# A change to a kernel

A Trainium2 kernel in raw Bass. Each change is traced through the code before it is run; then its result is given, and at the end why.

## The inputs

From the reference program:

~~~python
D_MODEL = 1024
BATCH = 1
SEQ = 1024
DEPTH = 1
DEC_BATCH = 8
DEC_SEQ = 4
PAST_LEN = 1024
PAGE_SIZE = 128
MIX_WIDTH = D_MODEL
GLA_WIDTH = MIX_WIDTH // 2
GLA_HEADS = 4
GLA_DV = GLA_WIDTH // GLA_HEADS
GLA_DK = GLA_DV // 2
GLA_KEY = GLA_HEADS * GLA_DK
GLA_GATE_RANK = 16
GLA_GATE_TAU = 16.0
GLA_CHUNK = 64
DSA_WIDTH = MIX_WIDTH - GLA_WIDTH
DSA_HEADS = 8
DSA_HEAD_DIM = DSA_WIDTH // DSA_HEADS
DSA_KV_HEADS = 2
DSA_KV_WIDTH = DSA_KV_HEADS * DSA_HEAD_DIM
IDX_HEADS = 4
IDX_DIM = 64
TOPK_MAX = 256
Q_BLOCK = 128
N_GROUPS = 4
EXPERTS_PER_GROUP = 4
N_EXPERTS = N_GROUPS * EXPERTS_PER_GROUP
TOP_K_IN_GROUP = 2
D_EXPERT = 256
EPS = 1e-6
IN_SIZES = (GLA_KEY, GLA_KEY, GLA_WIDTH, GLA_GATE_RANK, GLA_WIDTH,
            DSA_WIDTH, DSA_KV_WIDTH, DSA_KV_WIDTH, IDX_HEADS * IDX_DIM, IDX_DIM, IDX_HEADS)
IN_TOTAL = sum(IN_SIZES)
kernel_name = "hymba_gla_dsa_hmoe_adaln_step"
_gather_rows = jax.vmap(lambda a, i: a[i])
~~~

The reference program's inputs, by name, type and shape:

~~~text
x_prompt: float32 [1, 1024, 1024]
x_sample: float32 [8, 4, 1024]
cache_k: float32 [1, 80, 128, 2, 64]
cache_v: float32 [1, 80, 128, 2, 64]
cache_idx_k: float32 [1, 80, 128, 64]
state_gla: float32 [1, 8, 4, 64, 128]
page_table: int32 [8, 8]
c_prompt: float32 [1, 1024]
c_sample: float32 [8, 1024]
w_ada: float32 [1, 1024, 6144]
b_ada: float32 [1, 6144]
norm1_g: float32 [1, 1024]
w_in: float32 [1, 1024, 2644]
w_gla_gate2: float32 [1, 16, 256]
b_gla_gate: float32 [1, 256]
gla_norm_g: float32 [1, 128]
w_out: float32 [1, 1024, 1024]
norm2_g: float32 [1, 1024]
w_route_group: float32 [1, 1024, 4]
b_route_group: float32 [1, 4]
w_route_expert: float32 [1, 1024, 16]
b_route_expert: float32 [1, 16]
w_exp_gate: float32 [1, 16, 1024, 256]
w_exp_up: float32 [1, 16, 1024, 256]
w_exp_down: float32 [1, 16, 256, 1024]
final_norm_g: float32 [1024]
~~~

## The kernel

This version passes the check below. Parts that the changes do not touch are left out, as marked.

~~~python
from contextlib import ExitStack
import numpy as np
import concourse.bass as bass
from concourse import mybir
F32 = mybir.dt.float32
F16 = mybir.dt.float16
BF16 = mybir.dt.bfloat16
U16 = mybir.dt.uint16
I32 = mybir.dt.int32
ALU = mybir.AluOpType
ACT = mybir.ActivationFunctionType
AX = mybir.AxisListType
P = 128
D = 1024
KT = D // P
SEQ = 1024
NSEQ = 8
DT = 4
NS = NSEQ * DT
NT = SEQ // P
TILES = NT + 1
TOK = SEQ + NS
PAGES = 8
PAST = PAGES * P
LS = PAST + NS
# ... lines 26 to 31 left out
HD = 64
GQ = 4
TOPK = 256
# ... lines 35 to 37 left out
BLOCKS = (2 * TOK - NE) // BLK + NE
# ... lines 39 to 43 left out
BIG = 1e30
# ... lines 45 to 49 left out
HIGH_BITS, LOW_BITS = 15, 16
# ... lines 51 to 56 left out
def constants():
    s, t = np.arange(P)[:, None], np.arange(P)[None, :]
    n = np.arange(NS)
    same = n[:, None] // DT == n[None, :] // DT
    block_start = BLK * np.array([STREAM * (2 * (j % 2) + half) + j // 2 for half in range(2) for j in range(STEPS)])
    parts = {
        "ident": (s == t),
        "s_le_t": (s <= t),
        "future": BIG * (t > s),
        "s_lt_t": (s < t),
        "ones": np.ones((P, P)),
        "samp_rows": np.concatenate([(s == DT * (4 * half + t // 32) + t % DT) for half in range(2)], axis=1),
        "sel4": (s % NS == np.arange(NS)[None, :]),
        "samp_s_le_t": np.pad(same & (n[:, None] <= n[None, :]), ((0, P - NS), (0, 0))),
        "samp_hidden": np.pad(BIG * ~(same & (n[None, :] <= n[:, None])), ((0, P - NS), (0, 0))),
        "seq_row": np.pad(n[:, None] // DT == np.arange(NSEQ)[None, :], ((0, P - NS), (0, 0))),
        "inter_rows": np.concatenate([(s % 32 < 2 * DT) & (s % 32 // DT == half) & (n[None, :] == DT * (4 * of_set + s // 32) + s % DT)
# ... lines 74 to 76 left out
        "token_no": (P * np.arange(TILES)[None, :] + s) * (P * np.arange(TILES)[None, :] + s < TOK),
# ... lines 78 to 107 left out
INDEX_JOBS = [(i, s0, min(512, P * (i + 1) - s0)) for i in range(TOPK // P, NT) for s0 in range(0, P * (i + 1), 512)]
class Own:
    def __init__(self, engine, sem):
        self.engine, self.sem, self.n = engine, sem, 0
    def did(self, instruction):
        instruction.then_inc(self.sem, 1)
        self.n += 1
        return self.n
    def wait(self, n=None):
        self.engine.wait_ge(self.sem, self.n if n is None else n)
def hybrid_decoder_step(nc, place, a, a_out):
    jobs, first_gla, first_gr, first_dq = projections()
    n_jobs = len(jobs)
    job_of = {j: n for n, j in enumerate(jobs)}
    first_gqk = job_of["gqk_part", 0, 0]
    n_gqk = job_of["gv", 0, 0] - first_gqk
    m_dram = nc.dram_tensor("adaln_rows", (1 + NSEQ, 6 * D), F32, kind="Internal").ap()
    h2_dram = nc.dram_tensor("h2_rows", (TOK, D), F32, kind="Internal").ap()
    y_of_slot = nc.dram_tensor("y_of_slot", (SLOTS, D), F32, kind="Internal").ap()
    with ExitStack() as ctx:
        def sb(name, shape, dt=F32):
            return ctx.enter_context(nc.sbuf_tensor(name, shape, dt))
        def sem(name):
            return ctx.enter_context(nc.semaphore(name))
# ... lines 132 to 135 left out
        def K(name, r=P):
            at, w = place[name]
            return const[0:r, at:at + w]
# ... lines 139 to 151 left out
        marks = sb("marks", [P, 2, LS], U16)
        REP, HT, W, KS, G = 0, 7168, 15616, 23808, 38208
# ... lines 154 to 168 left out
        h_t = at(HT, KT, TOK)
# ... lines 170 to 173 left out
        dk_t = at(KS + 2304, TOK)
        ik_t = at(KS + 3360, TOK)
        iq_t = at(KS + 4416, 2, TOK)
        ik_rows = at(KS + 6528, TILES, HD)
        glr_t = at(KS + 7104, TOK)
# ... lines 179 to 183 left out
        score = [at(mask_at[i], P * (i + 1)) for i in range(NT)] + [at(mask_at[NT], LS)]
# ... lines 185 to 198 left out
        gq_t = at(G, 2, TOK)
        gk_t = at(G + 2112, 2, TOK)
        b_t = at(G + 4224, 2, TOK)
        gv = at(G + 6336, TILES, GW)
        tmp_t = at(REP + 4096, 2, TOK)
        reset16 = mem[:, REP + 6208:REP + 6208 + TOK // 2].bitcast(F16)
        attn_g = at(REP, 2, H_GLA, P)
        k_rows = at(REP + 1024, 2, 2, P)
# ... lines 207 to 260 left out
        s_top = sem("s_topk_steps")
# ... lines 262 to 264 left out
        q_own = at(REP + 4096, NSEQ, 2, 32)
        inter_rows = at(KS + 7104, 2, 2 * DV)
        k_own = at(REP + 4608, NSEQ, 2 * P, r=NS)
        state_in = at(G + 4224, NSEQ, 2, DV)
        dq_t = at(G, GQ, TOK)
        mix_t = at(HT, KT, TOK)
# ... lines 271 to 304 left out
        def at16(offset, *shape):
            n = int(np.prod(shape))
            v = at(offset, (n + 1) // 2).bitcast(F16)[:, 0:n]
# ... lines 308 to 357 left out
        top_t = sb("top_t", [P, 7], I32)
        top_try = sb("top_try", [P, 7], I32)
        top_keep = sb("top_keep", [P, 7], I32)
        top_keep_f = sb("top_keep_f", [P, 7])
        top_low = sb("top_low", [P, 7])
        top_try_low = sb("top_try_low", [P, 7])
        top_count = sb("top_count", [P, 7])
        top_want = sb("top_want", [P, 7])
        top_sign = sb("top_sign", [P, 7])
        top_cut = sb("top_cut", [P, 7])
# ... lines 368 to 375 left out
        s_mix_g_t = sem("s_mix_g_t")
# ... lines 377 to 383 left out
        s_experts_known = sem("s_experts_known")
        s_h2_turned = sem("s_h2_turned")
        s_h2 = sem("s_h2")
        s_gate_up = sem("s_gate_up")
        s_down = sem("s_down")
        s_y_ready = sem("s_y_ready")
# ... lines 390 to 395 stand in the diff
        s_state = sem("s_state")
        s_states_out = sem("s_states_out")
        s_state_samp = sem("s_state_samp")
        s_mix_g = sem("s_mix_g")
        s_rep2_loaded = sem("s_rep2_loaded")
# ... lines 401 to 415 left out
        s_masks = sem("s_masks")
# ... lines 417 to 469 left out
        turns = [(k, slot, b) for k, (pair, n) in enumerate(groups) for slot in range(2) for b in range(pair[slot] + 1)]
# ... lines 471 to 480 left out
        TOP_STEPS = HIGH_BITS * (TILES - 2 + 5) + 1 + LOW_BITS * (TILES - 2 + 4)
# ... lines 482 to 489 left out
        def load_pages(engine, b, found, name, to, loaded):
            cache = a[name][0]
            for p, page in enumerate(found[b]):
# ... lines 493 to 496 left out
        def _(sp):
# ... lines 498 to 503 left out
            def load_ada(n_pass, ring, between=lambda k: None):
                at_c = slice(n_pass * ADA_W, (n_pass + 1) * ADA_W)
                for k in range(KT + 1):
                    between(k)
                    n = n_pass * (KT + 1) + k
# ... lines 509 to 553 left out
            sp.wait_ge(s_top, TOP_STEPS)
# ... lines 555 to 568 left out
            sp.wait_ge(s_mix_g_t, TILES)
# ... lines 570 to 580 left out
            def load_gate_up(j, half, e, needed):
                for n, name in enumerate(("w_exp_gate", "w_exp_up")):
# ... lines 583 to 622 left out
        def _(pool):
            own = Own(pool, s_own_pool)
            def rep_rows(dst, chunk, loaded):
                c = slice(chunk * D, (chunk + 1) * D)
                pool.dma_start(dst[:, 0, :], m_dram[0:1, c].to_broadcast([P, D])).then_inc(loaded, 16)
                for t in range(DT):
                    pool.dma_start(dst[t:NS:DT, 1, :], m_dram[1:1 + NSEQ, c]).then_inc(loaded, 16)
# ... lines 630 to 638 left out
            for half in range(2):
                of_rows = lambda x: x.rearrange("p (q h t) -> p q h t", q=4, t=DT)[:, :, 0:GQ, :]
                own.did(pool.tensor_tensor(of_rows(iw_spread[:, half, :]), of_rows(K("samp_rows", NS)[:, half * P:(half + 1) * P]),
                                           iw[0:NS, NT, :].unsqueeze(1).unsqueeze(3).to_broadcast([NS, 4, GQ, DT]), ALU.mult))
# ... lines 643 to 655 left out
            own.did(pool.memset(reset16[:, 0:SEQ:P], 0.0))
            own.did(pool.memset(reset16[:, SEQ:TOK:DT], 0.0))
            own.did(pool.memset(score[1][:, 0:P], 0.0))
            own.did(pool.tensor_copy(score[0], K("future")))
            own.did(pool.tensor_copy(score[1][:, P:2 * P], K("future")))
# ... lines 661 to 665 left out
                    pool.dma_start(m_dram[:, n * ADA_W + c * ADA_C:n * ADA_W + (c + 1) * ADA_C],
                                   ada_m1[QUAD * c:QUAD * c + 1 + NSEQ, :]).then_inc(s_ada_stored[n - 1], 16)
            pool.memset(state[:, :, :], 0.0).then_inc(s_pool_prepared, 1)
            pool.wait_ge(s_gate_dve, GQ_READY)
            own.did(pool.memset(q_own[:, :, :, :], 0.0))
            own.wait()
# ... lines 672 to 683 stand in the diff
                pool.dma_start(a_out["gla_state_prompt"][0, 0, 2 * j:2 * j + 2].rearrange("a k v -> (a k) v"), state[:, j, :]).then_inc(s_states_out, 16)
            pool.wait_ge(s_state_samp, 1)
            for j in range(2):
                pool.dma_start(a_out["gla_state_sample"][0, :, 2 * j:2 * j + 2].rearrange("b a k v -> (a k) b v"), state_in[:, :, j, :]).then_inc(s_states_out, 16)
            pool.wait_ge(s_proj, job_of["gr", NT, 0] + 1)
            load_pages(nc.gpsimd, RING - 1, found, "cache_k", near_pages, s_kp)
            pool.wait_ge(s_top, TOP_STEPS)
# ... lines 691 to 696 left out
            for n in range(2):
                for g in range(GQ):
                    head = (n * GQ + g) * DT
                    last = pool.tensor_copy(dq_samp[n * HD:(n + 1) * HD, :, head:head + DT],
                                            dq_t[n * HD:(n + 1) * HD, g, SEQ:TOK].rearrange("p (b t) -> p b t", t=DT))
            last.then_inc(s_dq_samp, 1)
# ... lines 703 to 714 left out
            pool.tensor_copy(lt16, K("s_lt_t"))
            pool.tensor_copy(ones16, K("ones"))
            pool.tensor_copy(place16, K("place_no"))
            pool.tensor_copy(block16, K("block_start"))
            pool.tensor_copy(token16, K("token_no")).then_inc(s_pool_prepared, 1)
# ... lines 720 to 744 left out
            for i in range(TILES):
                r = rows(i)
                for n, y in enumerate((y_a, y_b)):
# ... lines 748 to 752 left out
        def _(pe):
            ident = K("ident")
# ... lines 755 to 762 left out
            def ada_products(ring, n_pass, k):
                n = n_pass * (KT + 1) + k
                slot = n % len(ring)
                pe.wait_ge(s_ada[slot], 16 * (n // len(ring) + 1))
                for c in range(4):
                    w = ring[slot][0:P if k < KT else 1, c * ADA_C:(c + 1) * ADA_C]
                    x = c_t[:, k, :] if k < KT else K("ones", 1)[:, 0:QUAD]
                    mm = pe.matmul(psum[QUAD * c:QUAD * (c + 1), ADA_BANK[n_pass], :], x, w, start=(k == 0), stop=(k == KT))
# ... lines 771 to 787 left out
            def project(n):
# ... lines 789 to 801 left out
                if kind in ("gv", "gr") and i == NT:
                    pe.wait_ge(s_evac, job_of[f"{kind}_part", 0, 0] + 1)
                    mm = pe.matmul(bank[0:NS, :], K("sel4"), samp_part, start=True, stop=True)
                elif kind in ("gqk", "dq") and c == 2:
                    pe.wait_ge(s_evac, job_of[f"{kind}_part", 0, 0] + 1)
                    mm = pe.matmul(bank[:, 0:NS], samp_part[:, i * P:(i + 1) * P], K("sel4"), start=True, stop=True)
                elif kind.endswith("_part"):
# ... lines 809 to 813 left out
                    for k in range(KT):
                        g = slice(QUAD * (k % 4), QUAD * (k % 4) + QUAD)
                        mm = pe.matmul(bank[g, :], h_t[:, k, SEQ:TOK], w[:, k, :], start=(k < 4), stop=(k >= 4))
                elif kind in ("tm_dsa", "gv", "gr"):
                    parts = {"tm_dsa": [(w_dsa, 0, 256, 0), (w_dsa, C_IK - C_DKV, HD + GQ, 256)],
                             "gv": [(w_slot[1], 0, 512, 0)], "gr": [(w_slot[0], 0, 512, 0)]}[kind]
                    for w, c0, width, to in parts:
                        for k in range(KT):
                            mm = pe.matmul(bank[0:rows(i), to:to + width], h_t[:, k, cols(i)], w[:, k, c0:c0 + width],
                                           start=(k == 0), stop=(k == KT - 1))
                elif kind == "iq_samp":
                    for k in range(KT):
                        mm = pe.matmul(bank[0:NS, 0:GQ * HD], h_t[:, k, SEQ:TOK], w_dsa[:, k, C_IQ - C_DKV:C_IK - C_DKV],
# ... lines 827 to 866 left out
            def index_job(job):
                i, s0, width = INDEX_JOBS[job]
                for h in range(GQ):
# ... lines 870 to 873 left out
                    pe.matmul(psum[:, 4 + h, 0:width], iq_t[half, h // 2, cols(i)], ik_t[half, s0:s0 + width],
# ... lines 875 to 883 left out
            def own_logits():
                pe.wait_ge(s_ixs_relu, IQ_TURNED)
                for of_set in range(2):
                    mm = pe.matmul(psum[:, 3, (2 + of_set) * NS:(3 + of_set) * NS],
                                   iq_own[0:HD, SET * of_set:SET * (of_set + 1), :].rearrange("p b r -> p (b r)"), ik_t[0:HD, SEQ:TOK],
# ... lines 889 to 924 left out
            for c, (t0, n_t) in enumerate(TOKEN_CHUNKS):
                for of_set in range(2):
                    mm = pe.matmul(psum[0:NS, (4, 5, 7)[c], 0:n_t], iw_set[:, of_set, :], relu_samp[:, of_set, t0:t0 + n_t],
                                   start=(of_set == 0), stop=(of_set == 1))
            mm.then_inc(s_ixs_sum, 1)
            slices = [(n_pass, k) for n_pass in (1, 2) for k in range(KT + 1)]
            for n in range(first_gla, first_gqk):
# ... lines 932 to 938 stand in the diff
            pe.wait_ge(s_ada_m, 3)
            pe.wait_ge(s_score, NT - 2 + 1)
            half_of = lambda h: slice(DK * (h % 2), DK * (h % 2) + DK)
            pe.wait_ge(s_gate_dve, GK_READY)
            pe.wait_ge(s_gate_dve, GQ_READY)
            for c in range(TILES):
# ... lines 945 to 947 left out
                for h in HEADS_BY_HALF:
                    if h == 1:
                        own.wait()
                    mm = pe.matmul(psum[0:r, 2 + c % 2, h * r:(h + 1) * r], gk_t[half_of(h), h // 2, at_c], gq_t[half_of(h), h // 2, at_c],
# ... lines 952 to 955 left out
                if c >= 1:
                    pe.wait_ge(s_gla_k_kept, c)
# ... lines 958 to 961 left out
                if ("dq", c - GQ, 0) in job_of and c - GQ >= 0:
                    project(job_of["dq", c - GQ, 0])
                if c == NT - 1:
                    project(job_of["gr_part", 0, 0])
                pe.wait_ge(s_attn_masked, c + 1)
                if c < NT:
                    pe.wait_ge(s_state_mid, c + 1)
                else:
                    pe.wait_ge(s_own_rows, 1)
                    pe.wait_ge(s_st_in, 32)
                    for of_set in range(2):
                        for j in range(2):
                            for b in range(4 * of_set, 4 * of_set + 4):
                                mm = pe.matmul(psum[32 * (b % 4):32 * (b % 4) + 32, 3, (of_set * 2 + j) * DV:(of_set * 2 + j + 1) * DV],
                                               q_own[:, b, j, :], state_in[:, b, j, :], start=True, stop=True)
                    mm.then_inc(s_inter, 1)
                if c >= 2:
                    pe.wait_ge(s_o_kept, c - 1)
                if c < NT:
                    for h in HEADS_BY_HALF:
# ... lines 982 to 985 left out
                        mm = pe.matmul(o, gq_t[half_of(h), h // 2, at_c], state_mid[half_of(h), h // 2, :], start=False, stop=True)
                        if h == 2:
                            own.did(mm)
                else:
                    pe.wait_ge(s_inter_kept, 1)
                    o = psum[0:r, 5 + c % 2, :]
                    for half in range(2):
                        for of_set in range(2):
                            of_rows = K("inter_rows")[:, (of_set * 2 + half) * NS:(of_set * 2 + half + 1) * NS]
# ... lines 995 to 1000 left out
                if c < NT:
                    pe.wait_ge(s_gla_k_kept, c + 1)
                    if c >= 1:
                        pe.wait_ge(s_state, c)
                    for h in range(H_GLA):
                        mm = pe.matmul(psum[half_of(h), 7, (h // 2) * DV:(h // 2 + 1) * DV], k_rows[:, c % 2, h // 2, half_of(h)],
                                       gv[:, c, h * DV:(h + 1) * DV], start=True, stop=True)
                    mm.then_inc(s_kv, 1)
# ... lines 1009 to 1014 stand in the diff
                        for h in range(H_GLA):
                            o = (b % 2) * 2 * DV + (h // 2) * DV
                            mm = pe.matmul(psum[half_of(h), bank, o:o + DV], k_own[:, b, (h // 2) * P + (h % 2) * DK:(h // 2) * P + (h % 2) * DK + DK],
                                           gv[0:NS, NT, h * DV:(h + 1) * DV], start=True, stop=True)
                    mm.then_inc(s_kv, 1)
# ... lines 1020 to 1054 left out
            def turn_mix_g(i):
                r = rows(i)
                pe.wait_ge(s_mix_g, i + 1)
                if i >= 2:
                    pe.wait_ge(s_mix_g_t, i - 1)
                for k in range(4):
# ... lines 1061 to 1070 stand in the diff
                    pe.matmul(psum[:, 4 + 2 * half + c, :], visible, score[NT][0:NS, c * 512:(c + 1) * 512], start=False, stop=True)
# ... lines 1072 to 1077 stand in the diff
                    t = pe.transpose(psum[:, 4 + 2 * half + p // 4, (p % 4) * P:(p % 4 + 1) * P], p_samp[:, half, p * P:(p + 1) * P], ident)
                t = pe.transpose(psum[0:NS, 2 + half, 0:P], p_samp[:, half, PAST:LS], ident)
                t.then_inc(s_p_samp_turned, 1)
            def score_pair(u):
                i, g, _, _ = unit_of(u)
                _, slot, second, _ = units[u]
# ... lines 1084 to 1130 left out
            def out_products():
                pe.wait_ge(s_row_min, len(units))
                pe.wait_ge(s_w_out_loaded, 48)
                for c in range(2):
                    for k in range(KT):
                        g = slice(QUAD * (k % 4), QUAD * (k % 4) + QUAD)
                        mm = pe.matmul(psum[g, 2 + c, :], mix_t[:, k, SEQ:TOK], w_out[:, k, c * 512:(c + 1) * 512], start=(k < 4), stop=(k >= 4))
                mm.then_inc(s_out_part, 1)
            for m, (k, slot, b) in enumerate(turns):
# ... lines 1140 to 1153 left out
            def out_project(i):
# ... lines 1155 to 1159 left out
                for c in range(2):
                    if i == NT:
                        mm = pe.matmul(psum[0:r, 2 * (i % 2) + c, :], K("sel4"), out_part[:, c, :], start=True, stop=True)
# ... lines 1163 to 1267 left out
        def _(act):
# ... lines 1269 to 1277 left out
            def keep_ada(n_pass, m):
                act.wait_ge(s_ada_used, (n_pass + 1) * (KT + 1))
                if n_pass == 2:
                    act.wait_ge(s_ada_stored[0], 64)
                act.activation(m, psum[:, (2, 2, 3)[n_pass], :], copy).then_inc(s_ada_m, 1)
            act.wait_ge(s_const, 48)
            act.wait_ge(s_ss, 2)
            for g in range(TILES // 3):
# ... lines 1286 to 1291 left out
                own.did(act.activation(rstd[:, at_g], ss[:, at_g], ACT.Ln, scale=1.0 / D, bias=K("eps")))
# ... lines 1293 to 1297 left out
            for k in range(MOD_DVE, KT):
                last = act.activation(h_t[:, k, 0:SEQ], h_t[:, k, 0:SEQ], ACT.Identity, scale=gain1_t[:, k, 0:1], bias=shift1_t[:, k, 0:1])
            last.then_inc(s_h_t, 1)
            def keep(n):
# ... lines 1302 to 1317 left out
                elif kind == "gqk":
                    if i < 2:
                        k = act.activation(gq_t[:, i, t0:t0 + n_t], bank[:, 0:n_t], copy, scale=DK ** -0.5)
# ... lines 1321 to 1349 left out
            def relu_job(job):
                i, s0, width = INDEX_JOBS[job]
                for h in range(GQ):
# ... lines 1353 to 1356 left out
                    act.activation(relu_out[:, h, 0:width], psum[:, 4 + h, 0:width], ACT.Relu, scale=HD ** -0.5).then_inc(s_relu, 1)
            def keep_queries():
                act.wait_ge(s_ixs, IQ_TURNED)
                act.activation(iw_set, psum[:, 3, 0:2 * NS].rearrange("p (s t) -> p s t", s=2), copy)
                for h in range(GQ):
                    kept = act.activation(iq_own[:, :, h * DT:(h + 1) * DT], psum[:, 2, h * NS:(h + 1) * NS].rearrange("p (b t) -> p b t", b=NSEQ), copy)
# ... lines 1363 to 1392 left out
            act.activation(tmp_t, tmp_t, ACT.Ln, bias=K("one")).then_inc(s_gate_act, 1)
# ... lines 1394 to 1396 left out
            sums = tmp_t[:, :, 0:SEQ].rearrange("p j (c t) -> p j c t", t=P)
            act.activation(e_mid, sums[:, :, :, P // 2 - 1], ACT.Exp, scale=1 / TAU)
            act.activation(e_last, sums[:, :, :, P - 1], ACT.Exp, scale=1 / TAU)
            act.activation(e_seq, tmp_t[:, :, SEQ + DT - 1:TOK:DT], ACT.Exp, scale=1 / TAU)
# ... lines 1401 to 1415 left out
            def rstd_gla(i):
                r = rows(i)
                own.wait(squared[i])
                act.activation(rstd_g[0:r, i, :], ss_g[0:r, i, :], ACT.Sqrt, scale=1.0 / DV, bias=K("eps", r)).then_inc(s_rstd_g, 1)
            for c in range(TILES):
# ... lines 1421 to 1424 left out
                act.activation(k_rows[0:r, c % 2, :, :], psum[0:r, 4, 0:2 * P].rearrange("p (j k) -> p j k", j=2), copy).then_inc(s_gla_k_kept, 1)
# ... lines 1426 to 1436 left out
                    own.wait(squared[-1])
                for h in range(H_GLA):
                    n = own.did(act.activation(squares[0:r, h * DV:(h + 1) * DV], psum[0:r, 5 + c % 2, h * DV:(h + 1) * DV], ACT.Square, accum_out=ss_g[0:r, c, h:h + 1]))
                squared.append(n)
                act.activation(gv[0:r, c, :], psum[0:r, 5 + c % 2, :], copy).then_inc(s_o_kept, 1)
                if c >= 1:
                    rstd_gla(c - 1)
            rstd_gla(TILES - 1)
            act.wait_ge(s_own_rows, 1)
            for n in range(first_dq, n_jobs):
                keep(n)
            act.wait_ge(s_proj, n_jobs)
            for b in range(NSEQ):
                act.wait_ge(s_k_pages_turned, b + 1)
                if b >= SET:
                    act.wait_ge(s_k_seq_used, 1)
                turned = psum[:, 0:2, :] if b % 2 else psum[:, 2:4, :]
                act.activation(k_seq_t[:, b % SET, :].rearrange("p (c n) -> p c n", c=2), turned, copy).then_inc(s_k_seq_t, 1)
            def keep_mix_g(i):
                r = rows(i)
                act.wait_ge(s_mix_g_turned, i + 1)
# ... lines 1458 to 1471 stand in the diff
                act.wait_ge(s_p_samp_turned, half + 1)
                act.activation(p_samp_t[:, half, 0:PAGES, :].rearrange("p (c k) r -> p c (k r)", c=2), psum[:, 4 + 2 * half:6 + 2 * half, :], copy)
                act.activation(p_samp_t[0:NS, half, PAGES, :], psum[0:NS, 2 + half, 0:P], copy).then_inc(s_p_samp_t, 1)
            act.wait_ge(s_p_inv, 1)
            for half in range(2):
                act.wait_ge(s_o_samp, half + 1)
                act.activation(o_samp[:, half, :], psum[:, 4 + 2 * half, 0:P], copy, scale=p_sum[:, 2 * half:2 * half + 1]).then_inc(s_o_samp_rows, 1)
            for half in range(2):
                act.wait_ge(s_v_pages_used, half + 1)
                for n in range(2):
                    of_head = psum[n * HD:(n + 1) * HD, 5 + 2 * half, 0:P].rearrange("p (b n g t) -> p n g b t", b=SET, n=2, g=GQ)[:, n]
                    at_tokens = slice(SEQ + half * SET * DT, SEQ + (half + 1) * SET * DT)
                    for g in range(GQ):
                        kept = act.activation(mix_t[n * HD:(n + 1) * HD, 4 + g, at_tokens].rearrange("p (b t) -> p b t", t=DT), of_head[:, g], copy)
# ... lines 1486 to 1503 left out
            o_after = {GROUP_BLOCKS * k + (pair[0] if slot == 0 else GROUP_BLOCKS - 1) + KEPT_AFTER: (k, slot)
                       for k, (pair, n) in enumerate(groups) for slot in range(2)}
            for u in range(PER_GROUP):
                exponent(u)
            for m, (k, slot, b) in enumerate(turns):
# ... lines 1509 to 1520 left out
            def square2(i):
# ... lines 1522 to 1525 left out
                act.activation(rstd[0:r, i:i + 1], ss[0:r, i:i + 1], ACT.Sqrt, scale=1.0 / D, bias=K("eps", r)).then_inc(s_rstd2, 1)
# ... lines 1527 to 1570 left out
            for i in range(TILES):
# ... lines 1572 to 1575 left out
                act.activation(y_rstd[0:r, i:i + 1], y_ss[0:r, i:i + 1], ACT.Sqrt, scale=1.0 / D, bias=K("eps", r)).then_inc(s_y_rstd, 1)
        @block.vector
        def _(dve):
# ... lines 1579 to 1606 left out
            for k in range(MOD_DVE):
                last = own.did(dve.tensor_scalar(h_t[:, k, 0:SEQ], h_t[:, k, 0:SEQ], gain1_t[:, k, 0:1], shift1_t[:, k, 0:1], ALU.mult, ALU.add))
            samp = h_t[:, :, SEQ:TOK].rearrange("p k (s t) -> p k s t", t=DT)
            of_seq = lambda m: m[:, :, 1:].unsqueeze(3).to_broadcast([P, KT, NSEQ, DT])
# ... lines 1611 to 1614 left out
            for job, (i, s0, width) in enumerate(INDEX_JOBS):
                to = score[i][:, s0:s0 + width]
                for h in range(GQ):
# ... lines 1618 to 1620 left out
                    x, w = relu_out[:, h, 0:width], iw[:, i, h:h + 1]
# ... lines 1622 to 1627 left out
                if s0 + width == P * (i + 1):
                    dve.wait_ge(s_ix_sum, n)
                    dve.tensor_tensor(score[i][:, i * P:], score[i][:, i * P:], K("future"), ALU.subtract).then_inc(s_score, 1)
            rowsets = [(i, P, P * (i + 1)) for i in range(2, NT)] + [(NT, NS, LS)]
            n_sets = len(rowsets)
            def count_above(cuts, compare, sets=range(n_sets)):
                start = own.n
                for step, j in enumerate(sets):
                    i, r, width = rowsets[j]
                    if step >= 2:
                        own.wait(start + step - 1)
                    own.did(dve.tensor_scalar(marks[0:r, j % 2, 0:width].bitcast(F16), score[i][0:r, 0:width], cuts[j], None,
                                              compare, ALU.add, accum_out=top_count[0:r, j:j + 1]))
            def choose_sign(sets):
                some = slice(sets[0], sets[-1] + 1)
                own.wait()
                count_above([0.0] * n_sets, ALU.is_ge, sets)
                own.wait()
                own.did(dve.tensor_scalar(top_sign[:, some], top_count[:, some], float(TOPK), None, ALU.is_ge))
                own.wait()
                for j in sets:
                    width = rowsets[j][2]
                    own.did(dve.tensor_scalar(top_want[:, j:j + 1], top_sign[:, j:j + 1], float(TOPK - (width - TOPK + 1)),
                                              float(width - TOPK + 1), ALU.mult, ALU.add))
                own.wait()
                own.did(dve.tensor_scalar(top_sign[:, some], top_sign[:, some], 2.0, -1.0, ALU.mult, ALU.add))
                own.wait()
                for j in sets:
                    i, r, width = rowsets[j]
                    own.did(dve.tensor_scalar(score[i][0:r, 0:width], score[i][0:r, 0:width], top_sign[0:r, j:j + 1], None, ALU.mult))
            own.did(dve.memset(top_count[:, :], 0.0))
            own.did(dve.memset(top_t[:, :], 0))
            dve.wait_ge(s_score, NT - 2)
            choose_sign(range(n_sets - 1))
            dve.wait_ge(s_ixs_sum, 1)
            own.did(dve.tensor_copy(score[NT][0:NS, 0:512], psum[0:NS, 4, :]))
            own.did(dve.tensor_copy(score[NT][0:NS, 512:PAST], psum[0:NS, 5, :]))
            dve.tensor_tensor(score[NT][0:NS, PAST:LS], psum[0:NS, 7, 0:NS], K("samp_hidden", NS), ALU.subtract).then_inc(s_score, 1)
            dve.wait_ge(s_score, NT - 2 + 1)
            choose_sign(range(n_sets - 1, n_sets))
            own.wait()
            high = [halves[0:r, width_before[i]:width_before[i] + width].bitcast(BF16) for i, r, width in rowsets]
            low = [halves[0:r, width_before[i]:width_before[i] + width] for i, r, width in rowsets]
            for j, (i, r, width) in enumerate(rowsets):
                own.did(dve.tensor_copy(high[j], score[i][0:r, 0:width].bitcast(BF16)[:, 1:2 * width:2]))
            own.wait()
            def count_halves(base, values, cuts):
                for j, (i, r, width) in enumerate(rowsets):
                    if j >= 2:
                        dve.wait_ge(s_top, base + j - 1)
                    dve.tensor_scalar(marks[0:r, j % 2, 0:width].bitcast(values[j].dtype), values[j], cuts[0:r, j:j + 1], None,
                                      ALU.is_ge, ALU.add, accum_out=top_count[0:r, j:j + 1]).then_inc(s_top, 1)
            steps = n_sets + 5
            dve.tensor_copy(top_try[:, :], top_t[:, :]).then_inc(s_top, 1)
            def seek_high(first, last):
                with dve.Fori(first, last) as bit:
                    dve.wait_ge(s_top, bit * steps + 1)
                    dve.tensor_tensor(top_try[:, :], top_t[:, :], bits[:, bass.ds(bit, 1)].to_broadcast([P, n_sets]), ALU.bitwise_or).then_inc(s_top, 1)
                    dve.wait_ge(s_top, bit * steps + 2)
                    count_halves(bit * steps + 2, high, top_try[:, :].bitcast(F32))
                    dve.wait_ge(s_top, bit * steps + 2 + n_sets)
                    dve.tensor_tensor(top_keep_f[:, :], top_count[:, :], top_want[:, :], ALU.is_ge).then_inc(s_top, 1)
                    dve.wait_ge(s_top, bit * steps + 3 + n_sets)
                    dve.tensor_scalar(top_keep[:, :], top_keep_f[:, :], -1.0, None, ALU.mult).then_inc(s_top, 1)
                    dve.wait_ge(s_top, bit * steps + 4 + n_sets)
                    dve.tensor_tensor(top_try[:, :], top_try[:, :], top_keep[:, :], ALU.bitwise_and).then_inc(s_top, 1)
                    dve.wait_ge(s_top, bit * steps + 5 + n_sets)
                    dve.tensor_tensor(top_t[:, :], top_t[:, :], top_try[:, :], ALU.bitwise_or).then_inc(s_top, 1)
            def centre_gates():
# ... lines 1697 to 1704 left out
                sums = tmp_t[:, :, 0:SEQ].rearrange("p j (c t) -> p j c t", t=P)
                mid, end = sums[:, :, :, P // 2 - 1], sums[:, :, :, P - 1]
                dve.tensor_tensor(e_rest, end, mid, ALU.subtract).then_inc(s_gate_dve, 1)
                for j in range(2):
                    n = own.did(dve.tensor_tensor(b_t[:, j, 0:SEQ].rearrange("p (c t) -> p c t", t=P), sums[:, j],
                                                  mid[:, j].unsqueeze(2).to_broadcast([P, NT, P]), ALU.subtract))
                n = own.did(dve.tensor_copy(b_t[:, :, SEQ:TOK], tmp_t[:, :, SEQ:TOK]))
# ... lines 1712 to 1718 left out
            dve.wait_ge(s_top, HIGH_BITS * steps + 1)
            for j, (i, r, width) in enumerate(rowsets):
                cut = top_t[0:r, j:j + 1].bitcast(F32)
                own_low = score[i][0:r, 0:width].bitcast(U16)[:, 0:2 * width:2]
                mark = marks[0:r, j % 2, 0:width]
# ... lines 1724 to 1727 left out
                own.did(dve.scalar_tensor_tensor(mark, high[j], cut, own_low, ALU.is_equal, ALU.mult))
                own.wait()
                own.did(dve.tensor_scalar(low[j], high[j], cut, 65535.0, ALU.is_gt, ALU.mult))
                own.wait()
                joined.append(own.did(dve.tensor_tensor(low[j], low[j], mark, ALU.add)))
            own.did(dve.memset(top_low[:, :], 0.0))
            own.wait()
            base = HIGH_BITS * steps + 1
            low_steps = n_sets + 4
            assert TOP_STEPS == LOW_BITS * low_steps + base
            def seek_low(first, last):
                with dve.Fori(first, last) as bit:
                    low_bit = K("low_bits")[:, bass.ds(bit, 1)].to_broadcast([P, n_sets])
                    at_0 = bit * low_steps + base
                    dve.wait_ge(s_top, at_0)
                    dve.tensor_tensor(top_try_low[:, :], top_low[:, :], low_bit, ALU.add).then_inc(s_top, 1)
                    dve.wait_ge(s_top, at_0 + 1)
                    count_halves(at_0 + 1, low, top_try_low[:, :])
                    dve.wait_ge(s_top, at_0 + 1 + n_sets)
                    dve.tensor_tensor(top_keep_f[:, :], top_count[:, :], top_want[:, :], ALU.is_ge).then_inc(s_top, 1)
                    dve.wait_ge(s_top, at_0 + 2 + n_sets)
                    dve.tensor_tensor(top_keep_f[:, :], top_keep_f[:, :], low_bit, ALU.mult).then_inc(s_top, 1)
                    dve.wait_ge(s_top, at_0 + 3 + n_sets)
                    dve.tensor_tensor(top_low[:, :], top_low[:, :], top_keep_f[:, :], ALU.add).then_inc(s_top, 1)
            dve.wait_ge(s_evac, first_gqk + n_gqk)
            dve.wait_ge(s_gate_act, EXP_Q)
            dve.tensor_tensor(gq_t, gq_t, tmp_t, ALU.mult).then_inc(s_gate_dve, 1)
# ... lines 1755 to 1757 left out
            def mix_gla(i):
                r = rows(i)
                o = gv[0:r, i, :].rearrange("p (h v) -> p h v", h=H_GLA)
                dve.wait_ge(s_rstd_g, i + 1)
                own.wait(own.did(dve.reciprocal(rstd_g[0:r, i, :], rstd_g[0:r, i, :])))
                dve.wait_ge(s_evac, job_of["gr", i, 0] + 1)
                for h in range(H_GLA):
# ... lines 1765 to 1770 stand in the diff
                dve.wait_ge(s_attn, c + 1)
                if c >= 2:
                    dve.wait_ge(s_o, c - 1)
                if c < NT:
                    dve.tensor_tensor(attn_g[:, c % 2, :, :], psum[:, 2 + c % 2, :].rearrange("p (h t) -> p h t", h=H_GLA),
                                      K("s_le_t").unsqueeze(1).to_broadcast([P, H_GLA, P]), ALU.mult).then_inc(s_attn_masked, 1)
                    if c >= 1:
                        dve.wait_ge(s_o, c)
                        dve.wait_ge(s_state, c)
                    dve.tensor_tensor(state_mid, state, spread(e_mid[:, :, c], DV), ALU.mult).then_inc(s_state_mid, 1)
                else:
# ... lines 1782 to 1787 stand in the diff
                if c < NT:
                    n = own.did(dve.tensor_tensor(state_new, psum[:, 7, 0:2 * DV].rearrange("p (j v) -> p j v", j=2), spread(e_rest[:, :, c], DV), ALU.mult))
                    n = own.did(dve.tensor_tensor(state, state, spread(e_last[:, :, c], DV), ALU.mult))
                    own.wait(n)
                    dve.tensor_tensor(state, state, state_new, ALU.add).then_inc(s_state, 1)
                    if c >= 1:
                        mix_gla(c - 1)
                else:
                    mix_gla(c - 1)
                    dve.wait_ge(s_o, TILES)
                    for q, bank in enumerate((2, 3, 4, 7)):
                        s2 = state_in[:, 2 * q:2 * q + 2, :, :].rearrange("p b j v -> p (b j v)")
                        n = own.did(dve.tensor_tensor(s2, s2, psum[:, bank, :], ALU.add))
                    own.wait(n)
                    for j in range(2):
# ... lines 1803 to 1838 stand in the diff
                own.did(dve.tensor_reduce(p_min[:, 2 + n:3 + n], psum[:, n, 0:NS], AX.X, ALU.min))
                own.wait()
                dve.tensor_tensor(p_min[:, n:n + 1], p_min[:, n:n + 1], p_min[:, 2 + n:3 + n], ALU.min).then_inc(s_samp_min, 1)
            dve.wait_ge(s_p_samp_exp, 2)
            own.did(dve.tensor_tensor(p_sum[:, 0:4:2], p_sum[:, 0:4:2], p_sum[:, 1:4:2], ALU.add))
            own.wait()
            dve.reciprocal(p_sum[:, 0:4:2], p_sum[:, 0:4:2]).then_inc(s_p_inv, 1)
            dve.wait_ge(s_mix_g_t, TILES)
            def mask_and_min(u):
                i, g, n, x = unit_of(u)
                k = units[u][0]
                width = P * (i + 1)
# ... lines 1851 to 1854 left out
                if i >= 2:
                    dve.wait_ge(s_masks, i - 1)
                banks = psum[:, score_bank(u):score_bank(u) + (width + 511) // 512, :].rearrange("p c s -> p (c s)")[:, 0:width]
                dve.tensor_tensor_reduce(x, banks, score[i], 1.0, 3 * BIG, ALU.add, ALU.min,
# ... lines 1859 to 1873 left out
            for g, r in ((0, P), (1, NS)):
                last = own.did(dve.scalar_tensor_tensor(gain2[0:r, g, :], gain2[0:r, g, :], 1.0, norm2[0:r, :], ALU.add, ALU.mult))
            own.wait(last)
# ... lines 1877 to 1916 left out
            def first_largest(x, to, at_col):
                step(dve.tensor_reduce(col9[:, at_col, :], x, AX.X, ALU.max))
                step(dve.tensor_tensor(to, x, over(col9[:, at_col, :], TILES, EG), ALU.is_equal))
                step(dve.tensor_tensor_scan(count_run.rearrange("p i e -> p (i e)"), K("run_on"), to.rearrange("p i e -> p (i e)"), 0.0, ALU.mult, ALU.add))
                step(dve.scalar_tensor_tensor(to, count_run, 1.0, to, ALU.is_equal, ALU.mult))
# ... lines 1922 to 1930 left out
            step(dve.scalar_tensor_tensor(le, e_hot[:, 0], -BIG, le, ALU.mult, ALU.add))
# ... lines 1932 to 1941 left out
            step(dve.tensor_scalar(blocks_i, psum[:, 1, 0:NE], float(BLK - 1), None, ALU.add))
            step(dve.tensor_tensor(blocks_i, blocks_i, bits[:, HIGH_BITS + 1:HIGH_BITS + 2].to_broadcast([P, NE]), ALU.bitwise_and))
            step(dve.tensor_copy(blocks_of, blocks_i))
            step(dve.tensor_tensor_scan(blocks_end, K("ones")[:, 0:NE], blocks_of, 0.0, ALU.mult, ALU.add))
            own.did(dve.tensor_tensor(blocks_of, blocks_end, blocks_of, ALU.subtract))
            dve.tensor_scalar(ended[0:BLOCKS, :], blocks_end[0:BLOCKS, :], K("block_col", BLOCKS)[:, 0:1], None,
                              ALU.is_le, ALU.add, accum_out=expert_col[0:BLOCKS, :]).then_inc(s_routed, 1)
# ... lines 1949 to 1957 left out
            own.did(dve.tensor_tensor(slot_low, place16.unsqueeze(1).to_broadcast([P, 2 * TILES, BLK]), over(pair_low, 2 * TILES, BLK), ALU.is_equal))
            own.wait()
            step(dve.tensor_tensor(slot_block, block16.unsqueeze(1).to_broadcast([P, 2 * TILES, BLOCKS]),
                                   over(pair_block, 2 * TILES, BLOCKS), ALU.is_equal))
            for n in range(2):
                half_of = slice(n * TILES, (n + 1) * TILES)
                last = own.did(dve.tensor_tensor(slot_token[:, half_of], slot_block[:, half_of], over(token16, TILES, BLOCKS), ALU.mult))
# ... lines 1965 to 1968 left out
            step(dve.tensor_scalar(blocks[0:1, :], psum[0:1, 3, 0:BLOCKS], float(NE - 1), None, ALU.min))
# ... lines 1970 to 1978 left out
            own.did(dve.tensor_tensor(slot_low32, K("place_no").unsqueeze(1).to_broadcast([P, 2 * TILES, BLK]), over(pair_low, 2 * TILES, BLK), ALU.is_equal))
# ... lines 1980 to 1982 left out
            step(dve.tensor_scalar(row_of_slot, pair_block, float(BLK * STREAM), None, ALU.is_ge))
            for n in (2, 3):
                step(dve.scalar_tensor_tensor(row_of_slot, pair_block, float(n * BLK * STREAM), row_of_slot, ALU.is_ge, ALU.add))
            step(dve.scalar_tensor_tensor(row_of_slot, row_of_slot, float(BLK - 4 * BLK * STREAM), pair_low, ALU.mult, ALU.add))
# ... lines 1987 to 2033 left out
OUTPUTS = {
    "y_prompt": (1, SEQ, D), "y_sample": (NSEQ, DT, D),
    "k_prompt": (1, 1, NT, P, 2, HD), "v_prompt": (1, 1, NT, P, 2, HD), "idx_k_prompt": (1, 1, NT, P, HD),
    "gla_state_prompt": (1, 1, H_GLA, DK, DV),
    "k_sample": (1, NSEQ, DT, 2, HD), "v_sample": (1, NSEQ, DT, 2, HD), "idx_k_sample": (1, NSEQ, DT, HD),
# ... lines 2039 to 2052 left out
~~~

## The check

Each version is built for the chip and then run in the instruction-level simulator with its race detector on. The run must end, and the outputs must be finite and agree with the reference within bounds. A version can fail by a data race, a semaphore race, a deadlock, NaN or inf, wrong values, a read of memory that it has not written, or a refusal by the build. The simulator fills memory that was never written with NaN and refuses most reads of bytes that still belong to an earlier tile.

## Change 1, to the kernel above

~~~diff
--- before.py
+++ after.py
@@ -390,6 +390,7 @@
         s_pool_prepared = sem("s_pool_prepared")
         s_gla_k_kept = sem("s_gla_k_kept")
         s_own_rows = sem("s_own_rows")
+        s_k_own = sem("s_k_own")
         s_inter = sem("s_inter")
         s_inter_kept = sem("s_inter_kept")
         s_o_kept = sem("s_o_kept")
@@ -672,12 +673,8 @@
             for half in range(2):
                 at_half = slice(half * DK, half * DK + DK)
                 for j in range(2):
-                    pool.tensor_copy(q_own[at_half, :, j, half * DT:(half + 1) * DT],
-                                     gq_t[at_half, j, SEQ:TOK].rearrange("p (b t) -> p b t", t=DT))
-            pool.wait_ge(s_gla_k_kept, TILES)
-            for b in range(NSEQ):
-                last = pool.tensor_scalar(k_own[:, b, :], k_rows[0:NS, NT % 2, :, :].rearrange("p j c -> p (j c)"),
-                                          K("seq_row", NS)[:, b:b + 1], None, ALU.mult)
+                    last = pool.tensor_copy(q_own[at_half, :, j, half * DT:(half + 1) * DT],
+                                            gq_t[at_half, j, SEQ:TOK].rearrange("p (b t) -> p b t", t=DT))
             last.then_inc(s_own_rows, 1)
             pool.wait_ge(s_state, NT)
             for j in range(2):
@@ -932,7 +929,7 @@
                 project(n)
             for j in range(n_gqk):
                 project(first_gqk + j)
-                for n_pass, k in slices[j * len(slices) // n_gqk:(j + 1) * len(slices) // n_gqk]:
+                for n_pass, k in slices[j * len(slices) // (n_gqk - 3):(j + 1) * len(slices) // (n_gqk - 3)]:
                     ada_products(ada_ring1, n_pass, k)
             for n in range(first_gqk + n_gqk, first_gr):
                 project(n)
@@ -1009,6 +1006,7 @@
                 else:
                     pe.wait_ge(s_attn_masked, TILES)
                     pe.wait_ge(s_gla_k_kept, TILES)
+                    pe.wait_ge(s_k_own, 1)
                     pe.wait_ge(s_state, NT)
                     for b in range(NSEQ):
                         bank = (2, 3, 4, 7)[b // 2]
@@ -1061,10 +1059,7 @@
                     t = pe.transpose(psum[:, 2 + i % 2, k * r:(k + 1) * r], gv[0:r, i, k * P:(k + 1) * P], ident[0:r, 0:r])
                 t.then_inc(s_mix_g_turned, 1)
             pe.wait_ge(s_k_seq_t, NSEQ)
-            for i in range(TILES):
-                turn_mix_g(i)
             pe.wait_ge(s_masks, NT - 1)
-            pe.wait_ge(s_mix_g_t, TILES)
             for half in range(2):
                 visible = K("samp_rows", NS)[:, half * P:(half + 1) * P]
                 for c in range(2):
@@ -1072,6 +1067,9 @@
                 pe.matmul(psum[:, half, 0:NS], dq_samp[:, SET * half:SET * (half + 1), :].rearrange("p b r -> p (b r)"), dk_t[:, SEQ:TOK],
                           start=True, stop=False)
                 pe.matmul(psum[:, half, 0:NS], visible, score[NT][0:NS, PAST:LS], start=False, stop=True).then_inc(s_samp_scores, 1)
+            for i in range(TILES):
+                turn_mix_g(i)
+            pe.wait_ge(s_mix_g_t, TILES)
             for half in range(2):
                 pe.wait_ge(s_p_samp_exp, half + 1)
                 for p in range(PAGES):
@@ -1458,14 +1456,16 @@
                 act.activation(mix_t[:, 0:4, cols(i)], psum[:, 2 + i % 2, 0:4 * r].rearrange("p (k t) -> p k t", k=4), copy,
                                scale=gla_g[:, 0:1]).then_inc(s_mix_g_t, 1)
             act.wait_ge(s_w_small, 128)
-            for i in range(TILES):
-                keep_mix_g(i)
             for half in range(2):
+                for i in range(3 * half, 3 * half + 3):
+                    keep_mix_g(i)
                 act.wait_ge(s_samp_min, half + 1)
                 act.activation(p_samp[:, half, 0:PAST].rearrange("p (c s) -> p c s", c=2), psum[:, 4 + 2 * half:6 + 2 * half, :], ACT.Exp,
                                scale=-1.0, bias=p_min[:, half:half + 1], accum_out=p_sum[:, 2 * half:2 * half + 1])
                 act.activation(p_samp[:, half, PAST:LS], psum[:, half, 0:NS], ACT.Exp,
                                scale=-1.0, bias=p_min[:, half:half + 1], accum_out=p_sum[:, 2 * half + 1:2 * half + 2]).then_inc(s_p_samp_exp, 1)
+            for i in range(6, TILES):
+                keep_mix_g(i)
             act.wait_ge(s_states_out, 64)
             act.wait_ge(s_mix_g, TILES)
             for half in range(2):
@@ -1765,6 +1765,39 @@
                     last = dve.scalar_tensor_tensor(o[:, h, :], o[:, h, :], rstd_g[0:r, i, h:h + 1], silu_gr[0:r, i % 2, h * DV:(h + 1) * DV],
                                                     ALU.mult, ALU.mult)
                 last.then_inc(s_mix_g, 1)
+            def find_cuts():
+                dve.wait_ge(s_top, TOP_STEPS)
+                own.did(dve.tensor_copy(top_try[:, :], top_low[:, :]))
+                own.wait()
+                own.did(dve.tensor_tensor(top_t[:, :], top_t[:, :], top_try[:, :], ALU.bitwise_or))
+                own.wait()
+                own.did(dve.tensor_scalar(top_keep_f[:, :], top_t[:, :].bitcast(F32), 2.0 ** -126, None, ALU.is_ge))
+                own.wait()
+                own.did(dve.tensor_tensor(top_cut[:, :], top_t[:, :].bitcast(F32), top_keep_f[:, :], ALU.mult))
+                own.wait()
+                own.did(dve.tensor_tensor(top_cut[:, :], top_cut[:, :], top_sign[:, :], ALU.mult))
+                for j, (i, r, width) in enumerate(rowsets):
+                    own.did(dve.tensor_scalar(score[i][0:r, 0:width], score[i][0:r, 0:width], top_sign[0:r, j:j + 1], None, ALU.mult))
+                own.wait()
+                count_above([top_cut[0:r, j:j + 1] for j, (i, r, width) in enumerate(rowsets)], ALU.is_gt)
+                own.wait()
+                own.did(dve.tensor_scalar(top_want[:, :], top_count[:, :], -1.0, float(TOPK), ALU.mult, ALU.add))
+            def make_mask(j):
+                i, r, width = rowsets[j]
+                x, cut = score[i][0:r, 0:width], top_cut[0:r, j:j + 1]
+                mark, run = marks[0:r, 0, 0:width].bitcast(F16), marks[0:r, 1, 0:width].bitcast(F16)
+                if j >= 1:
+                    dve.wait_ge(s_masks, j)
+                own.did(dve.tensor_scalar(mark, x, cut, None, ALU.is_equal))
+                own.wait()
+                own.did(dve.tensor_tensor_scan(run, mark, mark, 0.0, ALU.add, ALU.max))
+                own.wait()
+                own.did(dve.scalar_tensor_tensor(mark, run, top_want[0:r, j:j + 1], mark, ALU.is_le, ALU.mult))
+                own.wait()
+                own.did(dve.scalar_tensor_tensor(mark, x, cut, mark, ALU.is_gt, ALU.add))
+                own.wait()
+                dve.tensor_scalar(x, mark, -BIG, BIG, ALU.mult, ALU.add).then_inc(s_masks, 1)
+            MASKS_FIRST = 3
             spread = lambda e, w: e.unsqueeze(2).to_broadcast([P, 2, w])
             for c in range(TILES):
                 r = rows(c)
@@ -1782,6 +1815,14 @@
                     dve.tensor_tensor(attn_samp.rearrange("p (h t) -> p h t", h=H_GLA),
                                       psum[0:NS, 2 + c % 2, 0:H_GLA * NS].rearrange("p (h t) -> p h t", h=H_GLA),
                                       K("samp_s_le_t", NS).unsqueeze(1).to_broadcast([NS, H_GLA, NS]), ALU.mult).then_inc(s_attn_masked, 1)
+                    dve.wait_ge(s_gla_k_kept, TILES)
+                    for b in range(NSEQ):
+                        last = dve.tensor_scalar(k_own[:, b, :], k_rows[0:NS, NT % 2, :, :].rearrange("p j c -> p (j c)"),
+                                                 K("seq_row", NS)[:, b:b + 1], None, ALU.mult)
+                    last.then_inc(s_k_own, 1)
+                    find_cuts()
+                    for j in range(MASKS_FIRST):
+                        make_mask(j)
                 if c < NT:
                     seek_low(c * LOW_BITS // NT, (c + 1) * LOW_BITS // NT)
                 dve.wait_ge(s_kv, c + 1)
@@ -1803,36 +1844,8 @@
                         s2 = dve.tensor_tensor(state_in[:, :, j, :], state_in[:, :, j, :], e_seq[:, j, :].unsqueeze(2).to_broadcast([P, NSEQ, DV]), ALU.mult)
                     s2.then_inc(s_state_samp, 1)
             mix_gla(TILES - 1)
-            dve.wait_ge(s_top, TOP_STEPS)
-            own.did(dve.tensor_copy(top_try[:, :], top_low[:, :]))
-            own.wait()
-            own.did(dve.tensor_tensor(top_t[:, :], top_t[:, :], top_try[:, :], ALU.bitwise_or))
-            own.wait()
-            own.did(dve.tensor_scalar(top_keep_f[:, :], top_t[:, :].bitcast(F32), 2.0 ** -126, None, ALU.is_ge))
-            own.wait()
-            own.did(dve.tensor_tensor(top_cut[:, :], top_t[:, :].bitcast(F32), top_keep_f[:, :], ALU.mult))
-            own.wait()
-            own.did(dve.tensor_tensor(top_cut[:, :], top_cut[:, :], top_sign[:, :], ALU.mult))
-            for j, (i, r, width) in enumerate(rowsets):
-                own.did(dve.tensor_scalar(score[i][0:r, 0:width], score[i][0:r, 0:width], top_sign[0:r, j:j + 1], None, ALU.mult))
-            own.wait()
-            count_above([top_cut[0:r, j:j + 1] for j, (i, r, width) in enumerate(rowsets)], ALU.is_gt)
-            own.wait()
-            own.did(dve.tensor_scalar(top_want[:, :], top_count[:, :], -1.0, float(TOPK), ALU.mult, ALU.add))
-            for j, (i, r, width) in enumerate(rowsets):
-                x, cut = score[i][0:r, 0:width], top_cut[0:r, j:j + 1]
-                mark, run = marks[0:r, 0, 0:width].bitcast(F16), marks[0:r, 1, 0:width].bitcast(F16)
-                if j >= 1:
-                    dve.wait_ge(s_masks, j)
-                own.did(dve.tensor_scalar(mark, x, cut, None, ALU.is_equal))
-                own.wait()
-                own.did(dve.tensor_tensor_scan(run, mark, mark, 0.0, ALU.add, ALU.max))
-                own.wait()
-                own.did(dve.scalar_tensor_tensor(mark, run, top_want[0:r, j:j + 1], mark, ALU.is_le, ALU.mult))
-                own.wait()
-                own.did(dve.scalar_tensor_tensor(mark, x, cut, mark, ALU.is_gt, ALU.add))
-                own.wait()
-                dve.tensor_scalar(x, mark, -BIG, BIG, ALU.mult, ALU.add).then_inc(s_masks, 1)
+            for j in range(MASKS_FIRST, n_sets):
+                make_mask(j)
             for n in range(2):
                 dve.wait_ge(s_samp_scores, n + 1)
                 own.did(dve.tensor_reduce(p_min[:, n:n + 1], psum[:, 4 + 2 * n:6 + 2 * n, :], AX.XY, ALU.min))
~~~

### Trace

1. The hunks in order.
 - Semaphores: adds `s_k_own`.
 - Pool: drops its `s_gla_k_kept` wait and the eight `k_own` products. `s_own_rows` moves to the last `q_own` copy.
 - PE, ada: 18 slices spread by `n_gqk - 3` in place of `n_gqk`; ADA banks 2 and 3, `ada_ring1`.
 - PE, c == NT: adds `pe.wait_ge(s_k_own, 1)`.
 - PE, sample scores: `turn_mix_g` (banks 2, 3) and the `s_mix_g_t` wait go after the sample score matmuls (banks 0, 1, 4 to 7).
 - ACT: `keep_mix_g` split 0-2, 3-5, 6-8 around the two sample exponents.
 - DVE: `find_cuts` and `make_mask` become functions. At c == NT the DVE writes `k_own`, raises `s_k_own`, finds cuts and makes masks 0-2. Masks 3-6 follow `mix_gla(TILES - 1)`.

2. `s_own_rows` on Pool. The copies go to partitions 0-63 (half 0), then 64-127 (half 1), with `last` being half 1, j 1. Could it signal before half 0 has landed? The Trainium skill's GPSIMD page says that each core takes its share of N+1 after its share of N, and that completion joins all eight cores, idle ones included. So cores 0-3 must have passed their half 0 work. The memset before is closed by `own.wait()`.

3. `s_own_rows` has two printed waiters. PE needs only `q_own` there. ACT waits before `keep(first_dq...)`, because `dq_t = at(G, GQ, TOK)` covers `gq_t`; the Pool reads of `gq_t` are exactly the copies now signalled. Could ACT's later `keep` now overwrite `k_rows` while DVE reads it? The printed targets give no overlap: `dq_t` is G to G+4224 and `k_rows` is REP+1024 to REP+1536. The other targets inside `keep` are left out, but `samp_part` is already refilled by `gr_part` inside the GLA loop, while `k_rows` is live. No fault shows.

4. `k_own` on DVE. It covers REP+4608 to REP+6656, over the tail of `tmp_t` (REP+4096 to 6208) and part of `reset16` (6208 to 6736). Is a reader of these still active? The last printed one is `dve.tensor_tensor(gq_t, gq_t, tmp_t, ALU.mult)`, which raises `s_gate_dve`. PE waits for `GK_READY` and `GQ_READY` before any GLA chunk, and DVE waits `s_attn, c + 1` from that PE work. The chain closes it. `q_own` ends at REP+4608 and does not touch it.
 Inputs: `k_rows[0:NS, 0]` after `dve.wait_ge(s_gla_k_kept, TILES)`, and the constant `seq_row` pointer, all SBUF fp32 starting at partition 0. Legal for DVE.

5. `k_own` to PE. The eight products write disjoint `k_own[:, b, :]`. Only b = 7 signals; the Trainium skill gives VectorE a strict FIFO queue and a flush between operations, and the increment fires on completion. PE has `pe.wait_ge(s_k_own, 1)` before the first `k_own` matmul.
 Is there a cycle? DVE at c = 8 waits `s_attn` 9, `s_o` 7, then `s_gla_k_kept` 9. `s_gla_k_kept` comes from ACT on bank 4, and none of the printed PE waits leading to those signals needs `s_k_own`. PE then waits `s_attn_masked` 9, which DVE raised earlier. No cycle.
 Later Pool reuse of REP: Pool waits `s_state_samp`, which DVE raises after `s_kv` 9, hence after PE has read `k_own`. Covered.

6. `find_cuts` at c = 8. `s_top` must reach TOP_STEPS. `seek_low` ran for c = 0..7 with ranges 0-2, 2-4, ..., 14-16, so all 16 bits have been issued. Nothing on another engine is needed. It reads `top_low`, `top_t`, `top_sign` and `score`, and writes, among others, `score`, `marks`, `top_cut` and `top_want`.
 Do later lines rely on these? Between masks 2 and 3 stand the state updates, `mix_gla(7)` and `mix_gla(8)`; the printed parts touch `state_in`, `gv`, `rstd_g` and `silu_gr`, not `top_cut` or `top_want`. Both persist until mask 6.

7. Mask counts. `rowsets` holds i = 2..7 plus NT, so `n_sets` = 7. `make_mask(0)` waits for nothing, 1 waits `s_masks` 1, 2 waits 2, 3 waits 3, 6 waits 6; each is met by the previous mask on the same queue. PE's `s_masks, NT - 1` is 7.
 `count_above` in the new place: `start = own.n`, step 2 waits start+1, which is the first count into `marks[:, 0]`. The closing `own.wait()` stands before `top_want`. `make_mask(0)` writes `marks` after that, and its first reader of `top_want` comes after two full `own.wait()` calls.

8. Ada slices. There are 2 x 9 = 18. With n = `n_gqk`, jobs j up to n-4 consume all 18 and the last three get empty slices, as Python slicing clips. No slice is skipped or repeated, and `start=(k == 0)`, `stop=(k == KT)` order is kept. The value of `n_gqk` is not printed; `gqk` has at least i 0..3 and chunks up to c 2 plus one part, which suggests 13. Could the earlier demand meet an SP load that waits on a later projection? The rest of `load_ada` and its waits are left out, so this is open but unsupported.

9. PE sample scores before the turns. Banks 0 and 1 are freed by `pe.wait_ge(s_k_seq_t, NSEQ)`, which covers all ACT reads of banks 0-3. Banks 4-7 continue groups with `start=False`; `turn_mix_g` never writes them. While PE turns into 2 and 3, DVE reduces banks 4, 5, 0, then 6, 7, 1; ACT reads 4, 5, 0 after `s_samp_min` 1. No shared bank.

10. Deadlock over the split. ACT: keep 0-2, wait `s_samp_min` 1, exp, keep 3-5, wait `s_samp_min` 2, exp, keep 6-8. PE issues both score halves first, then turns. Turn 5 waits `s_mix_g_t` 4, meaning keep 3, which is behind `s_samp_min` 1; that needs `s_samp_scores` 1, already issued. Turn 8 waits `s_mix_g_t` 7, keep 6, behind `s_samp_min` 2, needing score half 1, already issued. DVE reaches the minima after all masks and `mix_gla(8)`, so `s_mix_g` is 9 by then. The loop ends. Turn 2 waits for keep 0, which waits on nothing past turn 0.

11. PE then waits `s_mix_g_t, TILES` before the `p_samp` transposes, which use banks 2 + half. All ACT reads of 2 and 3 are done. Transposes into 4 + 2*half wait `s_p_samp_exp`, which follows ACT's reads. DVE's `s_mix_g_t, TILES` wait comes after `s_p_inv`, needing only `s_p_samp_exp` 2. Fine.

12. A remaining alias: ACT now writes `p_samp` while PE still reads `gv` for turns 3-8, where formerly all turns preceded it. `gv` is G+6336 to G+10944. The placement of `p_samp` is left out. If it shared `gv` bytes, this would race; no printed line shows it does. `mix_t` covers `h_t`, whose projections ended at `act.wait_ge(s_proj, n_jobs)`, so the later `keep_mix_g` is safe there.

13. Weighing. Every printed chain closes: counts, banks, `k_own` lifetime and the ACT/PE/DVE loop. The riskiest new access that can be checked is the DVE write of `k_own` read by PE, closed by `pe.wait_ge(s_k_own, 1)`. What remains is an unseen alias of `p_samp` (a race) and an unseen SP wait in the ada loads (a deadlock). The forecast is a pass.

Verdict before the run: it passes the check (chance of passing: 77 in 100).

### Result

The version passed the check. It also gave the right result on a Trainium2 chip.

## Why change 1 passed

A near version failed with a semaphore race:

~~~text
SemaphoreRace: PE (I-5846) waits for semaphore $168 s_own_rows >= 1, which can be met by Pool (I-4256) (incremented it to 1) and also by DVE (I-10781) (incremented it to 2): on hardware the wait may pass after either.
~~~

From that version to this one:

~~~diff
--- before.py
+++ after.py
@@ -391,5 +391,5 @@
         s_gla_k_kept = sem("s_gla_k_kept")
         s_own_rows = sem("s_own_rows")
-        Q_OWN, K_OWN = 1, 2
+        s_k_own = sem("s_k_own")
         s_inter = sem("s_inter")
         s_inter_kept = sem("s_inter_kept")
@@ -965,5 +965,5 @@
                     pe.wait_ge(s_state_mid, c + 1)
                 else:
-                    pe.wait_ge(s_own_rows, Q_OWN)
+                    pe.wait_ge(s_own_rows, 1)
                     pe.wait_ge(s_st_in, 32)
                     for of_set in range(2):
@@ -1007,5 +1007,5 @@
                     pe.wait_ge(s_attn_masked, TILES)
                     pe.wait_ge(s_gla_k_kept, TILES)
-                    pe.wait_ge(s_own_rows, K_OWN)
+                    pe.wait_ge(s_k_own, 1)
                     pe.wait_ge(s_state, NT)
                     for b in range(NSEQ):
@@ -1441,5 +1441,5 @@
                     rstd_gla(c - 1)
             rstd_gla(TILES - 1)
-            act.wait_ge(s_own_rows, Q_OWN)
+            act.wait_ge(s_own_rows, 1)
             for n in range(first_dq, n_jobs):
                 keep(n)
@@ -1820,5 +1820,5 @@
                         last = dve.tensor_scalar(k_own[:, b, :], k_rows[0:NS, NT % 2, :, :].rearrange("p j c -> p (j c)"),
                                                  K("seq_row", NS)[:, b:b + 1], None, ALU.mult)
-                    last.then_inc(s_own_rows, 1)
+                    last.then_inc(s_k_own, 1)
                     find_cuts()
                     for j in range(MASKS_FIRST):
~~~

The easiest place to break was the handover of two row sets that now come from two engines. Pool writes `q_own` and raises `s_own_rows`. DVE writes `k_own` and raises `s_k_own` with `last.then_inc(s_k_own, 1)`. PE waits `pe.wait_ge(s_own_rows, 1)` before the `q_own` matmuls and `pe.wait_ge(s_k_own, 1)` before the `k_own` matmuls.

The near version let DVE raise `s_own_rows` as well, with `Q_OWN, K_OWN = 1, 2`. The message names PE's wait for at least 1, met by Pool (I-4256) or by DVE (I-10781). In the printed lines DVE waits `s_attn`, `s_o` and `s_gla_k_kept` before `k_own`, and none of these follows Pool's `q_own` copies. A count of 1 therefore did not say which rows existed. Had DVE come first, PE could have read `q_own` too early; that order was not run. The rule, from the message, is that a wait must not be satisfiable by either of two unordered increments.

The other risk, a cycle through the split `keep_mix_g`, is avoided because PE issues both `s_samp_scores` increments before any `turn_mix_g`.

The trace in hindsight. The forecast was right. Step 5 decided it, with steps 2 and 3: one producer for each handover, and a PE wait on each. The trace never asked outright whether DVE and Pool could both raise one semaphore, which is the fault the near version shows. Step 10 soundly closed the deadlock question.

The recount agrees: seven row sets, 18 slices, `s_attn` 9, `k_own` from REP+4608 to REP+6656.

Step 8 guessed 13 for `n_gqk` and left the SP waits open; step 12 left the placement of `p_samp` open. The pass shows that neither became a deadlock or a reported race in the simulator. The correct chip run shows no harm in that run.

To carry over. When part of a block guarded by one semaphore moves to another engine, check that no wait on the old semaphore can be met by either engine's increment; where nothing orders the two and a wait counts only one of them, give each producer its own semaphore.
